# A change to a kernel

A Trainium2 kernel in raw Bass. Each change is traced through the code before it is run; then its result is given, and at the end why.

## The inputs

From the reference program:

~~~python
D_MODEL = 1024
BATCH = 1
SEQ = 512
DEPTH = 2
N_MIXERS = 2
CONV_CHANNELS = D_MODEL
CONV_WIDTH = 31
HEAD_DIM = 64
HEADS_PER_GROUP = 4
DILATION_PAIRS = ((128, 1), (512, 4), (2048, 16))
N_GROUPS = len(DILATION_PAIRS)
N_HEADS = N_GROUPS * HEADS_PER_GROUP
D_ATTN = N_HEADS * HEAD_DIM
N_BUCKETS = 32
REL_MAX_DISTANCE = 2048
D_FF = -(-8 * D_MODEL // (3 * 256)) * 256
EPS = 1e-6
N_CONV_LAYERS = (DEPTH + 1) // 2
N_ATTN_LAYERS = DEPTH // 2
NEG_INF = -1e30
DEPTH_2 = 1
RET_HEADS = 8
DSA_HEADS = 8
RET_WIDTH = RET_HEADS * HEAD_DIM
DSA_WIDTH = DSA_HEADS * HEAD_DIM
MIX_WIDTH = RET_WIDTH + DSA_WIDTH
IDX_HEADS = 8
IDX_DIM = 64
TOPK_MAX = 256
RET_CHUNK = 128
Q_BLOCK = 128
D_FF_2 = 2816
CONV_WIDTH_2 = 3
ROPE_THETA = 10000.0
IN_SIZES = (RET_WIDTH, RET_WIDTH, RET_WIDTH, RET_WIDTH,
            DSA_WIDTH, HEAD_DIM, HEAD_DIM,
            IDX_HEADS * IDX_DIM, IDX_DIM, IDX_HEADS)
_drawn_inputs = setup_inputs
def setup_inputs(seed=0):
    out = dict(first_inputs(seed))
    for name, value in second_inputs(seed + 1).items():
        if name != "x":
            out[name + "_2"] = value
    return out
def setup_inputs(seed=0):
    import zlib
    import numpy as np
    out = dict(_drawn_inputs(seed))
    spreads = {}
    factors = {'conv_b_pw1': 2.685,
     'conv_ln_b': 3.103,
     'mix_norm_post_2': 3.507,
     'ffn_norm_pre_2': 3.483,
     'ffn_norm_post_2': 5.084,
     'conv_b_2': 7.058}
    for name, (base, spread) in spreads.items():
        noise = np.random.default_rng([zlib.crc32(name.encode()), seed]).standard_normal(out[name].shape)
        drawn = base * np.exp(spread * noise) if base else spread * noise
        out[name] = __import__('jax').numpy.asarray(drawn.astype(out[name].dtype))
    for name, factor in factors.items():
        out[name] = (out[name] * factor).astype(out[name].dtype)
    return out
~~~

## The kernel

This version passes the check below. Parts that the changes do not touch are left out, as marked.

~~~python
import concourse.bass as bass
from concourse import mybir
from concourse.alu_op_type import AluOpType as ALU
from contextlib import ExitStack
F32 = mybir.dt.float32
F32R = mybir.dt.float32r
ACT = mybir.ActivationFunctionType
AX = mybir.AxisListType
P = 128
SEQ = 512
D_MODEL = 1024
DT = D_MODEL // P
CONV_WIDTH = 31
FF_TILES = 22
FF_HALF = FF_TILES // 2
EPS = 1e-6
COLS = 256
UNIT_K = FF_HALF
FIRST_COLS = DT // 2 * COLS
LAYERS = [("pw1", 8, 8), ("pw2", 4, 8),
          ("gu0a", 11, 8), ("dn0a", 4, 11), ("gu0b", 11, 8), ("dn0b", 4, 11),
          ("qkv", 9, 8), ("wo", 4, 6),
# ... lines 23 to 29 stand in the diff
RET_HEADS = 8
VECS = [("norm_mix0", 8), ("norm_mix1", 8), ("norm_ffn0", 8), ("norm_ffn1", 8), ("final", 8),
        ("b_pw1", 16), ("w_dw", CONV_WIDTH * 8), ("b_dw", 8), ("ln_g", 8), ("ln_b", 8), ("b_pw2", 8),
        ("mix_pre", 8), ("mix_post", 8), ("ffn_pre", 8), ("ffn_post", 8), ("conv3_w", 3 * 44), ("conv3_b", 44), ("masks", 8),
        ("ret_zeta", RET_HEADS), ("ret_carry", RET_HEADS // 2)]
MIX0, FFN0, MIX1, FFN1, FINAL, MIX_POST, FFN_PRE, FFN_POST = range(8)
X_BASE = {FFN0: 0, MIX1: 8, FFN1: 16, FINAL: 24, FFN_PRE: 40}
H_BASE = {MIX0: 0, FFN0: 8, MIX1: 16, FFN1: 24, FINAL: 32, FFN_PRE: 40}
Y_BASE = {MIX_POST: 0, FFN_POST: 8}
SS_ADDS = [4, 7, 7, 7, 7, 5, 7, 5]
POOL_LAST = 2
LN_PAIR = 4
LN_SUMS = [m for m in range(DT) if m != LN_PAIR + 1]
TOKEN_NORMS = [MIX0, MIX_POST, FFN_PRE, FFN_POST]
COPIED_NORMS = [FFN_PRE, FFN_POST]
SS_BASE = [sum(SS_ADDS[:n]) for n in range(8)]
HALF_TOKENS = SEQ // 2
HD = 64
GROUP_HEADS = 4
BUCKETS = 32
NEG = -1e30
DIAG = 384
TOPK = 128
PE_TILES = [(4, 0), (6, 10)]
PE_TAPS = [(m, t) for m, t0 in PE_TILES for t in range(t0, CONV_WIDTH)]
PE_ENDS = [n + 1 for n, (m, t) in enumerate(PE_TAPS) if t == CONV_WIDTH - 1]
DVE_TILES = [(0, 8, CONV_WIDTH), (2, 0, CONV_WIDTH), (3, 0, CONV_WIDTH), (6, 0, 10), (7, 0, CONV_WIDTH)]
DVE_TAPS = [12] * 7
POOL_TILES = [(0, 8), (1, CONV_WIDTH), (5, CONV_WIDTH)]
POOL_STEPS = [(m, t) for m, end in POOL_TILES for t in range(end + (end == CONV_WIDTH))]
POOL_ENDS = [len([x for x in POOL_STEPS if x[0] <= m]) for m, end in POOL_TILES]
SCALED = [n for n, (m, t) in enumerate(POOL_STEPS) if t >= (1 if m == 0 else 2) and t < CONV_WIDTH]
CHUNK, CHUNK_BUFS = 6, 4
CHUNKS = (len(PE_TAPS) + CHUNK - 1) // CHUNK
# ... lines 64 to 114 left out
        self.name, self.n, self.kt, self.base = name, n, kt, base
# ... lines 116 to 143 left out
def build(nc, a, out):
    layers, base = {}, 0
# ... lines 146 to 150 left out
    of_unit = [l for l in order for _ in range(l.n)]
    by_blocks = [layers[name].base + j for name in KINDS for j, kind in enumerate(KINDS[name]) if kind == "S"]
# ... lines 153 to 156 left out
    ctx = ExitStack()
    with ctx:
# ... lines 159 to 200 left out
        T_g = sb("T_g", [P, SEQ])
        T_u = sb("T_u", [P, SEQ])
# ... lines 203 to 213 left out
        E_hi = [sb(f"E_hi{k}", [P, 4, QUARTER], F32R, at=e_at[k]) for k in range(4)]
        E_lo = [sb(f"E_lo{k}", [P, 4, QUARTER], F32R, at=e_at[k] + 4096) for k in range(4)]
        EZ = [sb(f"EZ{k}", [P, 4, QUARTER], at=e_at[k] + 4096) for k in range(4)]
# ... lines 217 to 255 left out
        ISC = sb("ISC", [P, 3, SEQ], at=arena + 59392)
        LEFT = sb("LEFT", [P, 3, SEQ], at=arena + 59392)
        SSUM2 = sb("SSUM2", [P, SEQ], at=arena + 61440)
        SQ2 = sb("SQ2", [P, 2, SEQ], at=arena + 63488)
        WK = sb("WK", [P, SEQ], at=arena + 65536)
        AV = sb("AV", [P, 4, HD], at=arena + 67584)
        LEFT0 = sb("LEFT0", [P, P], at=arena + 68608)
        IW = sb("IW", [P, 4, 8], at=arena + 69632)
        TOP8 = sb("TOP8", [P, 8], at=arena + 69760)
        NEGMAX = sb("NEGMAX", [P, 2, 2], at=arena + 69824)
        DEN = sb("DEN", [P, 2, 2], at=arena + 69856)
        RDEN = sb("RDEN", [P, 2, 2], at=arena + 69888)
        A2 = [sb(f"A2{i}", [P, SEQ], at=tail(i)) for i in range(2)]
        RF = sb("RF", [P, SEQ], at=tail(4))
        XI = sb("XI", [P, RET_HEADS // 2, P], at=xi_at)
        KT = sb("KT", [P, 3, P], at=xi_at + 2048)
        STATE = sb("STATE", [P, 3, HD], at=tail(0) + 2048)
        QX = [sb(f"QX{i}", [P, 3, P], at=tail(5) + 1536 * i) for i in range(2)]
        TS = [sb(f"TS{i}", [P, SEQ], at=tail(2 + i)) for i in range(2)]
        TAP = [SQ[:, 0, :], SQ[:, 1, :], STD[:], T_hid[:], T_u[:], R[:]]
        TAP += [sb(f"TAP{i}", [P, SEQ], at=arena + 32256 + 2048 * i)[:] for i in range(5)]
        CV2 = sb("CV2", [P, SEQ], at=arena + 32256 + 2048 * 5)
        GATE = [T_act, T_g]
        ZERO = sb("ZERO", [P, SEQ], at=arena + 26112)
        UP_hi = sb("UP_hi", [P, 2, PADDED], F32R, at=arena + 17408)
        UP_lo = sb("UP_lo", [P, 2, PADDED], F32R, at=arena + 21760)
        D_hi = [sb(f"D_hi{i}", [P, CHUNK, P], F32R, at=tail(i)) for i in range(3)]
        D_hi.append(sb("D_hi3", [P, CHUNK, P], F32R, at=arena + 26112))
        D_lo = [sb(f"D_lo{i}", [P, CHUNK, P], F32R, at=tail(3 + i)) for i in range(3)]
        D_lo.append(sb("D_lo3", [P, CHUNK, P], F32R, at=arena + 26112 + 3072))
        tap_hi = sb("tap_hi", [P, CONV_WIDTH * DT], F32R, at=arena + 68352)
        tap_lo = sb("tap_lo", [P, CONV_WIDTH * DT], F32R, at=arena + 69344)
        T4 = [T_g, T_u, T_act, T_hid]
        LN_SQ = [SQ[:, 0, :], SQ[:, 1, :], T_u[:], T_act[:]]
# ... lines 290 to 296 stand in the diff
            if isinstance(j, At):
                return vecs[:, bass.ds(j.v(1, o), 1)]
            return vecs[:, o + j:o + j + 1]
        ident, ones, headsum, later = (cmat[:, i, :] for i in range(4))
        def behind(L, u):
            return int(u.parity != L.base % 2)
        def raw_block(b, s, n):
            return W_raw[b][:, 0:DT * COLS].rearrange("p (k s n c) -> p k s n c", s=2, n=2, c=P)[:, :, s, n, :]
        def raw_front(b):
            return W_raw[b][:, 0:DT * COLS].rearrange("p (k s n c) -> p s k n c", s=2, n=2, c=P)[:, :, :, 0, :]
        def front(w):
            return w[:, 0:2 * BLOCK].rearrange("p (s k c) -> p s k c", s=2, c=P)
# ... lines 309 to 316 stand in the diff
            return raw_in[u % 2], 16 * (u // 2) + 16
        def row_stat(kind, t, i, blk, n):
            h = 2 * (t % 2) + i
            if t < 2:
                return ST[:, 0, kind, :].rearrange("p (b h) -> p b h", h=4)[:, blk:blk + n, h:h + 1].rearrange("p b o -> p (b o)")
            return MD[:, t // 2 - 1, blk:blk + n, 4 * kind + h:4 * kind + h + 1].rearrange("p b o -> p (b o)")
        def part(q):
            return slice(q * HALF_TOKENS, (q + 1) * HALF_TOKENS)
        def tokens(ap, blk):
            return ap[:, blk * P:(blk + 1) * P]
        DILATION = (1, 4, 16)
        def permuted(ap, g):
            return ap.rearrange("p (r i) -> p i r", r=DILATION[g]) if g else ap
        def by_step(ap, g):
            return ap.rearrange("p (i r) -> p i r", r=DILATION[g]) if g else ap
        def unpermuted(ap, g):
            if g == 0:
                return ap
            if g == 1:
                return ap.rearrange("p (i b) -> p b i", b=4)
            return ap.rearrange("p (i r) -> p r i", r=16)
        def blocked(ap, g):
            if g == 0:
                return ap
            return ap.rearrange("p (b i) -> p b i", b=4 if g == 1 else 16)
        JOBS = dilated_jobs()
        def sem(name):
            return ctx.enter_context(nc.semaphore(name))
        x_in = [sem(f"x_in{i}") for i in range(4)]
        vec_in = sem("vec_in")
        const2_in = sem("const2_in")
        const_in = sem("const_in")
        eps_set = sem("eps_set")
        raw_in = [sem(f"raw_in{b}") for b in range(2)]
# ... lines 351 to 356 left out
        acc_free = sem("acc_free")
        glu_made = acc_free
# ... lines 359 to 385 left out
        xc_sq = sem("xc_sq")
# ... lines 387 to 393 left out
        x_half = sem("x_half")
# ... lines 395 to 485 left out
        u_lo = sem("u_lo")
        diag_made = sem("diag_made")
        conv_pe = sem("conv_pe")
# ... lines 489 to 496 left out
        gate_summed, SUMMED0 = xc_made, DT + 1
# ... lines 498 to 506 left out
        block = ctx.enter_context(nc.Block())
        gu_base = {f"gu{l}{h}": 22 * l + 11 * k for l in range(3) for k, h in enumerate("ab")}
        @block.sync
        def _(sp):
            def load(L, src, j):
                u = j.plus(L.base)
                b = u.parity
                if u.i is not None or u.c >= 2:
                    if u.i is None and u.c - 2 in by_blocks:
                        sp.wait_ge(slot_lo, SLOT0 + 3 * by_blocks.index(u.c - 2) + 3)
# ... lines 517 to 520 left out
            def swap_kv():
                for i, dst in enumerate((KK, II)):
                    sp.wait_ge(raw_made, i + 1)
                    for lo in (0, HD):
                        sp.dma_start(dst[lo:lo + HD, :], A2[i][0:HD, :]).then_inc(kv_in[i], 16)
                        for q in range(2):
                            sp.dma_start(TSK[lo + 32 * q:lo + 32 * q + 32, i, :],
# ... lines 528 to 549 left out
            for k, L in enumerate(order):
# ... lines 551 to 579 left out
                if L.name in KINDS:
# ... lines 581 to 594 left out
        def _(pe):
# ... lines 596 to 625 left out
            def unit(L, j, x_hi, x_lo, ready=None, between=None, beside_second=None):
                u = j.plus(L.base)
                pe.wait_ge(w_lo, u.v(1, 1))
                if u.i is not None or u.c >= 2:
                    pe.wait_ge(acc_free, u.v(1, -1))
# ... lines 631 to 680 left out
            def last_unit(L):
                u = L.base + L.n - 1
                pe.wait_ge(w_lo, u + 1)
                pe.wait_ge(acc_free, u - 1)
                for q in range(2):
                    if q:
                        pe.wait_ge(acc_free, u)
# ... lines 688 to 717 left out
            def bias_products():
# ... lines 719 to 721 left out
                pe.wait_ge(acc_free, layers["pw2"].base)
# ... lines 723 to 759 left out
            for j in range(1, L.n):
                pe.wait_ge(w_lo, j + 1)
                if j >= 2:
                    pe.wait_ge(acc_free, j - 1)
# ... lines 764 to 772 left out
            pe.wait_ge(acc_free, L.n)
# ... lines 774 to 794 left out
            def three_units(L):
                pe.wait_ge(w_lo, L.base + 2)
                pe.wait_ge(acc_free, L.base)
# ... lines 798 to 827 left out
            def block_product(L, b, i, k, first, last):
                dst = quarters(L, b)[(0, 1, 2, 0, 1, 0, 3)[i]]
# ... lines 830 to 837 left out
                else:
                    m, half = 2 * k + (i in (2, 4)), i == 4
                    cols = slice(QUARTER * half, QUARTER * half + QUARTER)
# ... lines 841 to 845 left out
            def block_unit(L, j, l):
                u = L.base + j
                b, s = u % 2, by_blocks.index(u)
                pe.wait_ge(w_lo, u + 1)
                pe.wait_ge(acc_free, u - 1)
# ... lines 851 to 866 left out
            def mixed(l, name, norm=None):
                L = layers[name]
                for j in range(L.n):
                    if kind(L, j) == "S":
# ... lines 871 to 875 left out
            def feed_forward(l, norm):
                if f"gu{l}a" in KINDS:
# ... lines 878 to 905 left out
            def dilated_scores(n):
# ... lines 907 to 910 left out
                for blk, c, w, keys in blks:
                    for i in range(2):
                        lo = HD * i
                        k = VQK[lo:lo + HD, 12 + t, :]
                        k = k[:, P * keys[0]:P * (keys[-1] + 1)] if t < 2 else tokens(k, blk)
                        last = nc.tensor.matmul(S_BANK[i][:, c:c + w], tokens(VQK[lo:lo + HD, 6 + t, :], blk), k,
# ... lines 917 to 931 left out
            def dilated_values(n):
# ... lines 933 to 938 left out
                for x, (blk, c, key) in enumerate(ch):
                    first = x == 0 or ch[x - 1][0] != blk
                    end = x + 1 == len(ch) or ch[x + 1][0] != blk
                    for i in range(2):
                        lo = HD * i
                        last = nc.tensor.matmul(PV_BANK[lo:lo + HD, blk * P:(blk + 1) * P], VT[:, t, key, lo:lo + HD],
# ... lines 945 to 981 left out
            for j in range(1, L.n):
                u = L.base + j
                pe.wait_ge(w_lo, u + 1)
                if j == 1:
                    pe.wait_ge(acc_free, u - 1)
# ... lines 987 to 1021 left out
            def index_scores(p):
# ... lines 1023 to 1029 left out
                for i in range(2):
                    lo, w = HD * i, P * (b + 1)
                    nc.tensor.matmul(AUX[(2 * p + i) % 4][:, 0:w], IQ[lo:lo + HD, t, b * P:(b + 1) * P],
                                     II[lo:lo + HD, 0:w], start=True, stop=True).then_inc(idx_ps, 1)
# ... lines 1034 to 1080 left out
            def ret_states(t):
                pe.wait_ge(ret_taken, RET_STEPS * t + 2)
                pe.wait_ge(rv_tok, 2 if t < 2 else 4)
                for b in range(3):
                    for i in range(2):
                        lo, c = HD * i, HD * (2 * t + i)
                        last = nc.tensor.matmul(RS_BANK[1][lo:lo + HD, HD * b:HD * (b + 1)], KT[:, b, lo:lo + HD],
                                                RVT[:, b, c:c + HD], start=True, stop=True)
                last.then_inc(ret_ps, 1)
            def ret_scores(t):
                pe.wait_ge(rope_made, (11, 12, 15, 16)[t])
                pe.wait_ge(ret_taken, RET_STEPS * t + 5)
                for b in range(4):
                    for i in range(2):
                        lo = HD * i
                        last = nc.tensor.matmul(tokens(RS_BANK[i], b), RQK[lo:lo + HD, 4 + t, P * b:P * (b + 1)],
                                                RQK[lo:lo + HD, t, P * b:P * (b + 1)], start=True, stop=True)
                        if b == 3:
                            last.then_inc(ret_ps, 1)
            def ret_values(t):
# ... lines 1101 to 1103 left out
                for b in range(4):
                    for i in range(2):
                        lo, c = HD * i, HD * (2 * t + i)
                        nc.tensor.matmul(RO_BANK[lo:lo + HD, P * b:P * (b + 1)], RVT[:, b, c:c + HD], tokens(A2[i], b),
                                         start=(b == 0), stop=False)
                pe.wait_ge(qx_made, t + 1)
                for b in range(1, 4):
                    for i in range(2):
                        lo = HD * i
                        last = nc.tensor.matmul(RO_BANK[lo:lo + HD, P * b:P * (b + 1)], STATE[lo:lo + HD, b - 1, :],
                                                QX[t % 2][lo:lo + HD, b - 1, :], start=False, stop=(b == 3))
# ... lines 1115 to 1165 left out
            for j in range(1, L.n):
                u = L.base + j
                pe.wait_ge(w_lo, u + 1)
                if j == 1:
                    pe.wait_ge(acc_free, u - 1)
# ... lines 1171 to 1174 left out
                        pe.wait_ge(inp_taken, 2 * (j - 1) + half + 1)
                    if (j, half) == (12, 1):
                        pe.wait_ge(a_e, 32)
                    for k in range(L.kt):
                        last = product(u % 2, L, half, k, H_hi, H_lo, INP_BANKS[j][half])
                        if k == L.kt - 1:
                            last.then_inc(acc_ready, 1)
                        beside(SLOTS * j + 8 * half + k)
            L = layers["wout"]
            pe.wait_ge(w_lo, L.base + 1)
            pe.wait_ge(inp_taken, 25)
            for k in (4, 5, 6, 7, 0, 1, 2, 3):
                if k < 4:
                    pe.wait_ge(m_lo_made, k + 1)
                else:
                    pe.wait_ge(a_lo_made, k - 3)
                for half in range(2):
                    last = product(L.base % 2, L, half, k, H_hi, H_lo, first=4, last=3)
                    if k == 3:
                        last.then_inc(acc_ready, 1)
            steps(pe, L.n, lambda j: None if j.i is None and j.c == 0 else unit(L, j, H_hi, H_lo), first=1)
            u = L.base + L.n - 1
            pe.wait_ge(acc_free, u)
            idle_products(PS[2 * ((u + 1) % 2)], 1)
            token_sum(MIX_POST)
            pe.wait_ge(r_made, MIX_POST + 1)
            token_spread(AUX[1], r_ps)
            idle_products(PS[2 * ((u + 1) % 2)], 3)
            feed_forward(2, FFN_PRE)
            last_unit(layers["dn2b"])
            last_sum(1)
            last_spread(1)
        def split_hi(act, L, j):
# ... lines 1208 to 1213 stand in the diff
            n = min(L.kt, DT) * COLS
            act.wait_ge(raw_in[b], u.half(16, 16))
            if u.i is not None or u.c >= 2:
                act.wait_ge(acc_ready, u.v(2, -2))
            i = nc.scalar.activation(W_hi[b][:, 0:n], W_raw[b][:, 0:n], ACT.Copy)
            if L.kt > DT:
                i = nc.scalar.activation(W_hi_tail[behind(L, u)][:], W_raw[b][:, n:n + TAIL], ACT.Copy)
            i.then_inc(w_hi, 1)
        def front_of(act, u):
            act.wait_ge(*raw_of(u))
            act.wait_ge(acc_ready, 2 * u - 2)
            nc.scalar.activation(front(W_hi[u % 2]), raw_front(u % 2), ACT.Copy).then_inc(front_hi, 1)
        def front_sums(act, u):
            b = u % 2
            act.wait_ge(sums_made, SUMS0 + 4 * by_blocks.index(u) + 2)
            nc.scalar.activation(W_hi[b][:, 2 * BLOCK:4 * BLOCK], W_sum[b][:, 2 * BLOCK:4 * BLOCK], ACT.Copy).then_inc(w_hi, 1)
        def slots_of(act, u):
            s, L = by_blocks.index(u), of_unit[u]
            act.wait_ge(acc_ready, max(2 * L.base, 2 * by_blocks[s - 1] + 2 if s else 0))
            for i in range(2):
                act.wait_ge(sums_made, SUMS0 + 4 * s + 3 + i)
                nc.scalar.activation(SLOT_hi[i][:], (SUM4[L.base % 2], SUM3)[i][:], ACT.Copy).then_inc(slot_hi, 1)
            nc.scalar.activation(blocked4(SLOT_hi[2][:]), raw_block(u % 2, 1, 1), ACT.Copy).then_inc(slot_hi, 1)
        @block.scalar
        def _(act):
            act.dma_start(X[:, 2:4, :], a["x"][:, 2:4, :]).then_inc(x_in[1], 16)
            act.dma_start(cmat[:, 0:2, :], a["cmat"][:, 0:2, :]).then_inc(const_in, 16)
            act.dma_start(X[:, 6:8, :], a["x"][:, 6:8, :]).then_inc(x_in[3], 16)
            act.wait_ge(eps_set, 2)
            warms = [0]
            def warm_table(function):
                if warms[0]:
                    act.wait_ge(warmed, warms[0])
# ... lines 1247 to 1295 left out
            for m in range(DT):
# ... lines 1297 to 1301 left out
                if m == 5:
                    hi_of(act, At(1), of_unit[1])
# ... lines 1304 to 1414 left out
            def last_hi(part):
                u = At(layers["wout"].base + layers["wout"].n + 1)
                n = of_unit[u.c].kt * COLS // 2
# ... lines 1418 to 1420 left out
                cols = slice(part * n, part * n + n)
# ... lines 1422 to 1441 left out
                        h_hi(norm, gain, At(m))
                        square(norm, At(m))
                    if j:
                        pair(j - 1, l)
                    even(norm, gain, j, l)
            def mixed_steps(name, l, norm=None):
                L, q0 = layers[name], gu_base[name]
                def silu(j):
                    act.wait_ge(gate_in, q0 + j + 1)
                    nc.scalar.activation(T_act[:], T_g[:], ACT.Silu).then_inc(gate_act, 1)
                def up_out(j):
                    u = L.base + j
                    act.wait_ge(acc_ready, 2 * u + 2)
                    nc.scalar.activation(T_u[:], PS[2 * (u % 2) + 1][:], ACT.Copy).then_inc(acc_free, 1)
                def weights(j, end=False):
                    if kind(L, j) == "P":
                        split_hi(act, L, At(j - 2))
                def take(j, i, dst):
                    u = L.base + j
                    s = by_blocks.index(u)
                    act.wait_ge(*((part_made, PART0 + 5 * s + (1, 2, 4)[i]) if i < 3 else (acc_ready, 2 * u + 1)))
                    nc.scalar.activation(dst, quarters(L, u % 2)[i == 1], ACT.Copy).then_inc(part_taken, 1)
                for j in range(L.n):
                    u = L.base + j
                    last, this, then = (kind(L, j + n) for n in (-1, 0, 1))
                    first = norm is not None and j == 0
                    second = norm is not None and j == 1
                    if first:
                        continue
                    if second:
                        std(norm)
                        weights(2)
                        silu(0)
# ... lines 1475 to 1486 stand in the diff
                    if this == "S":
                        take(j, 1, T_u[:, QUARTER:SEQ])
                    if then == "S":
                        front_sums(act, u + 1)
                    elif j and not second:
                        weights(j + 1)
                    if this == "S":
                        take(j, 2, T_g[:, QUARTER:SEQ])
                        take(j, 3, T_u[:, 0:QUARTER])
                    silu(j)
                    if this == "P" and then == "S":
                        slots_of(act, u + 1)
                up_out(L.n - 1)
                weights(L.n + 1)
                hid_hi(At(L.n - 1), q0)
            pair_steps("pw2", FFN0, "norm_ffn0", 0)
            mixed_steps("gu0a", 0, FFN0)
            add_steps("dn0a")
            mixed_steps("gu0b", 0)
            add_steps("dn0b", MIX1, "norm_mix1")
            L = layers["qkv"]
            def load_bias():
                act.wait_ge(scr_out, 16)
                t = bias_scratch.tensor
                def diagonals(h, rows, n):
                    return bass.AP(t, h * DIAG + rows - 1, [[12 * DIAG - 1, rows], [DIAG, GROUP_HEADS], [1, n]])
                act.dma_start(B0[:], diagonals(0, P, 2 * P)).then_inc(bias_in, 16)
                act.dma_start(B1[:], diagonals(4, P, P)).then_inc(bias_in, 16)
                act.wait_ge(pads_set, 3)
                for r in range(4):
                    act.dma_start(B2[32 * r:32 * r + 32, :, 32 * r:32 * r + 32], diagonals(8, 32, 32)).then_inc(bias_in, 16)
            def take_values(t):
                act.wait_ge(v_t, t + 1)
# ... lines 1520 to 1567 left out
            mixed_steps("gu1a", 1, FFN1)
            add_steps("dn1a")
            mixed_steps("gu1b", 1)
# ... lines 1571 to 1631 left out
            def keys_by_token(t):
# ... lines 1633 to 1636 left out
                for i in range(2):
                    lo = HD * i
                    nc.scalar.activation(KT[:, :, lo:lo + HD], PS[5][:, 0:3 * P].rearrange("p (b n) -> p b n", b=3)[:, :, lo:lo + HD],
# ... lines 1640 to 1720 left out
            def conv_gate_steps(name, j0, norm=None):
                L, q0 = layers[name], gu_base[name]
                def step(j):
# ... lines 1724 to 1731 left out
                    for i, y in enumerate((T_g, T_u)):
# ... lines 1733 to 1736 left out
                    nc.scalar.activation(T_act[:], T_g[:], ACT.Silu).then_inc(gate_act, 1)
# ... lines 1738 to 1893 left out
                                        XI[:, t:t + 1, :].to_broadcast([P, 3, P]), ALU.mult).then_inc(qx_made, 1)
            for j in ROPE_UNITS[3:]:
                rope(j)
                if INP_KINDS[j] == "rq":
                    for t in ((0, 1), (2, 3))[j == 9]:
                        queries_carried(t)
            add_squares(MIX_POST)
            for m in range(DT):
                add_square(FFN_PRE, At(m))
            nc.gpsimd.memset(GP[:, :, 0:2], 0.0).then_inc(pads_set, 1)
            add_squares(FFN_POST)
            for q in range(2):
                pool.wait_ge(r_copied, COPIED_NORMS.index(FFN_POST) + 1 + q)
                for i in range(POOL_LAST):
                    m, n = DT - POOL_LAST + i, POOL_LAST * q + i
                    pool.wait_ge(act_scaled, len(SCALED) + n + 1)
                    nc.gpsimd.tensor_tensor(Y[:, m, part(q)], Y[:, m, part(q)], R[:, part(q)], ALU.mult).then_inc(pool_tap, 1)
                    pool.wait_ge(pool_tap, len(POOL_STEPS) + n + 1)
                    nc.gpsimd.tensor_tensor(X[:, m, part(q)], X[:, m, part(q)], Y[:, m, part(q)], ALU.add).then_inc(x_pool, 1)
        @block.vector
        def _(dve):
            def h_lo(n, gain, m):
                dve.wait_ge(h_hi_made, m.v(1, H_BASE[n] + 1))
                dst = H_lo[:, bass.ds(m.v(), 1), :].rearrange("p o n -> p (o n)")
                hi = H_hi[:, bass.ds(m.v(), 1), :].rearrange("p o n -> p (o n)").bitcast(F32)
                src = X[:, bass.ds(m.v(), 1), :].rearrange("p o n -> p (o n)")
                scale = vec(gain, m) if gain is not None else FG[:, bass.ds(m.v(), 1)]
                nc.vector.scalar_tensor_tensor(out=dst, in0=src, scalar=scale, in1=hi, op0=ALU.mult,
                                               op1=ALU.subtract).then_inc(h_lo_made, 1)
            def rms(n):
                dve.wait_ge(std_made, n + 1)
                nc.vector.reciprocal(R[:], STD[:]).then_inc(r_made, 1)
                dve.wait_ge(r_made, n + 1)
            def split_lo(L, j):
# ... lines 1928 to 1933 stand in the diff
                n = min(L.kt, DT) * COLS
                dve.wait_ge(w_hi, u.v(1, 1))
                i = nc.vector.tensor_tensor(W_lo[b][:, 0:n], W_raw[b][:, 0:n], W_hi[b][:, 0:n].bitcast(F32), ALU.subtract)
                if L.kt > DT:
                    t = behind(L, u)
                    i = nc.vector.tensor_tensor(W_lo_tail[t][:], W_raw[b][:, n:n + TAIL], W_hi_tail[t][:].bitcast(F32), ALU.subtract)
                i.then_inc(w_lo, 1)
            def first_sums(u):
                b, n = u % 2, 4 * by_blocks.index(u)
                dve.wait_ge(*raw_of(u))
                dve.wait_ge(acc_ready, 2 * u - 2)
                one, two = (blocked4(W_sum[b][:, BLOCK * i:BLOCK * (i + 1)]) for i in (2, 3))
                nc.vector.tensor_tensor(one, raw_block(b, 0, 1), raw_block(b, 1, 1), ALU.add).then_inc(sums_made, 1)
                dve.wait_ge(sums_made, SUMS0 + n + 1)
                nc.vector.tensor_tensor(two, one, raw_block(b, 0, 0), ALU.subtract).then_inc(sums_made, 1)
            def other_sums(u):
                b, n = u % 2, 4 * by_blocks.index(u)
                two = blocked4(W_sum[b][:, 3 * BLOCK:4 * BLOCK])
                dve.wait_ge(sums_made, SUMS0 + n + 2)
                nc.vector.tensor_tensor(blocked4(SUM4[of_unit[u].base % 2][:]), raw_block(b, 1, 0), two, ALU.subtract).then_inc(sums_made, 1)
                nc.vector.tensor_tensor(blocked4(SUM3[:]), raw_block(b, 0, 0), raw_block(b, 0, 1), ALU.subtract).then_inc(sums_made, 1)
            def front_of(u):
                b = u % 2
                dve.wait_ge(front_hi, FRONT0 + by_blocks.index(u) + 1)
                nc.vector.tensor_tensor(front(W_lo[b]), raw_front(b), front(W_hi[b]).bitcast(F32), ALU.subtract)
            def front_sums(u):
                b = u % 2
                dve.wait_ge(w_hi, u + 1)
                dve.wait_ge(sums_made, SUMS0 + 4 * by_blocks.index(u) + 3)
                nc.vector.tensor_tensor(W_lo[b][:, 2 * BLOCK:4 * BLOCK], W_sum[b][:, 2 * BLOCK:4 * BLOCK],
                                        W_hi[b][:, 2 * BLOCK:4 * BLOCK].bitcast(F32), ALU.subtract).then_inc(w_lo, 1)
            def slots_of(u):
                b, s = u % 2, by_blocks.index(u)
                for i in range(2):
                    dve.wait_ge(slot_hi, SLOT_HI0 + 3 * s + i + 1)
                    nc.vector.tensor_tensor(SLOT_lo[i][:], (SUM4[of_unit[u].base % 2], SUM3)[i][:], SLOT_hi[i][:].bitcast(F32),
                                            ALU.subtract).then_inc(slot_lo, 1)
                dve.wait_ge(slot_hi, SLOT_HI0 + 3 * s + 3)
                nc.vector.tensor_tensor(blocked4(SLOT_lo[2][:]), raw_block(b, 1, 1), blocked4(SLOT_hi[2][:]).bitcast(F32),
                                        ALU.subtract).then_inc(slot_lo, 1)
# ... lines 1974 to 2002 left out
            lo_of(At(1), of_unit[1])
# ... lines 2004 to 2065 left out
            nc.vector.reciprocal(T_g[:], STD[:]).then_inc(ln_r, 1)
            dve.wait_ge(ln_r, 1)
            def ln_scale(m):
                nc.vector.tensor_tensor(CV[:, m, :], CV[:, m, :], T_g[:], ALU.mult).then_inc(ln_scaled, 1)
# ... lines 2070 to 2078 left out
            def add_steps(name, x0, norm=None, gain=None, bias=None):
                L = layers[name]
                def step(j):
                    u = j.plus(L.base)
                    b = u.parity
                    for half in range(2):
# ... lines 2085 to 2087 left out
                        if name in scaled:
                            n = 8 * scaled.index(name) + m.c
                            t = (T_g, T_u)[half]
# ... lines 2091 to 2098 left out
                        i.then_inc(x_ready, 1) if x0 is not None else i.then_inc(x_half, 1)
                    if x0 is not None:
                        dve.wait_ge(x_ready, j.v(2, x0 + 2))
                    else:
                        dve.wait_ge(x_half, j.v(2, (0 if name == "dn0a" else 8) + 2))
                    nc.vector.sem_inc(acc_free, 1)
# ... lines 2105 to 2109 left out
            def differences(norm, gain, p, l):
                n = 4 * (4 * l + p)
                one, two = slice(0, QUARTER), slice(QUARTER, SEQ)
                z, x, scale, e = ZB[p % 2], X[:, 2 * p + 1, :], vec(gain, 2 * p + 1), EZ[p]
                dve.wait_ge(z_made, Z0 + 4 * l + p + 1)
                nc.vector.tensor_tensor(e[:, 0, :], z[:, two], z[:, one], ALU.subtract).then_inc(diff_made, 1)
                nc.vector.scalar_tensor_tensor(out=e[:, 2, :], in0=x[:, two], scalar=scale, in1=z[:, two], op0=ALU.mult,
                                               op1=ALU.subtract).then_inc(diff_made, 1)
                dve.wait_ge(diff_made, DIFF0 + n + 1)
                nc.vector.scalar_tensor_tensor(out=e[:, 1, :], in0=x[:, two], scalar=scale, in1=e[:, 0, :], op0=ALU.mult,
                                               op1=ALU.subtract).then_inc(diff_made, 1)
                dve.wait_ge(diff_made, DIFF0 + n + 3)
                nc.vector.scalar_tensor_tensor(out=e[:, 3, :], in0=x[:, one], scalar=scale, in1=e[:, 1, :], op0=ALU.mult,
                                               op1=ALU.subtract).then_inc(diff_made, 1)
            def pair(p, l):
                dve.wait_ge(pair_hi, PAIR_HI0 + 4 * l + p + 1)
                nc.vector.tensor_tensor(E_lo[p][:], EZ[p][:], E_hi[p][:].bitcast(F32), ALU.subtract).then_inc(pair_lo, 1)
            def pair_steps(name, x0, norm, gain, l, bias=None):
                L = layers[name]
                for j in range(L.n):
                    u = L.base + j
                    if j:
                        differences(norm, gain, j - 1, l)
                    for half in range(2):
                        m = 2 * j + half
                        dve.wait_ge(acc_ready, 2 * u + half + 1)
                        x = X[:, m, :]
                        if bias is None:
                            i = nc.vector.tensor_tensor(x, x, PS[2 * (u % 2) + half][:], ALU.add)
                        else:
                            i = nc.vector.scalar_tensor_tensor(out=x, in0=PS[2 * (u % 2) + half][:], scalar=vec(bias, At(m)),
                                                               in1=x, op0=ALU.add, op1=ALU.add)
                        i.then_inc(x_ready, 1)
                    dve.wait_ge(x_ready, x0 + 2 * j + 2)
                    nc.vector.sem_inc(acc_free, 1)
                    for half in range(2):
                        h_lo(norm, gain, At(2 * j + half))
                    split_lo(L, At(j))
                    if j:
# ... lines 2149 to 2176 stand in the diff
                    nc.vector.tensor_tensor(T_hid[:], T_u[:], T_act[:], ALU.mult).then_inc(hid_made, 1)
                def hid_lo(j):
                    dve.wait_ge(hid_hi_made, q0 + j + 1)
                    nc.vector.tensor_tensor(HID_lo[:, j, :], T_hid[:], HID_hi[:, j, :].bitcast(F32),
                                            ALU.subtract).then_inc(hid_lo_made, 1)
                    dve.wait_ge(hid_lo_made, q0 + j + 1)
                def weights(j):
                    if kind(L, j) == "P":
                        split_lo(L, At(j - 2))
                for j in range(L.n):
                    u = L.base + j
                    last, this, then = (kind(L, j + n) for n in (-1, 0, 1))
                    second = norm is not None and j == 1
                    if norm is not None and j == 0:
                        continue
                    if second:
                        rms(norm)
                        gate(0)
                        differences(norm, gain, 3, l)
# ... lines 2196 to 2205 stand in the diff
                        hid_lo(j - 1)
                    if then == "S":
                        front_of(u + 1)
                        other_sums(u + 1)
                        front_sums(u + 1)
                    elif j and not second:
                        weights(j + 1)
                    if second:
                        pair(3, l)
                    gate(j)
                    if this == "P" and then == "S":
                        slots_of(u + 1)
                hid(L.n - 1)
                weights(L.n + 1)
                hid_lo(L.n - 1)
            def hidden(L, j, q0, lo=True):
                dve.wait_ge(gate_act, j.v(1, 8 + q0 + 1))
                nc.vector.tensor_tensor(T_hid[:], T_u[:], T_act[:], ALU.mult).then_inc(hid_made, 1)
                if lo:
                    split_lo(L, j)
                dve.wait_ge(hid_hi_made, j.v(1, q0 + 1))
                k = bass.ds(j.v(), 1)
                hi = HID_hi[:, k, :].rearrange("p o n -> p (o n)").bitcast(F32)
                nc.vector.tensor_tensor(HID_lo[:, k, :].rearrange("p o n -> p (o n)"), T_hid[:], hi,
                                        ALU.subtract).then_inc(hid_lo_made, 1)
                dve.wait_ge(hid_lo_made, j.v(1, q0 + 1))
            pair_steps("pw2", 0, FFN0, "norm_ffn0", 0, bias="b_pw2")
            mixed_steps("gu0a", 0, FFN0, "norm_ffn0")
            add_steps("dn0a", None)
            mixed_steps("gu0b", 0)
            add_steps("dn0b", 8, MIX1, "norm_mix1")
            L = layers["qkv"]
            def taken_qkv(j, half):
                kind, g = QKV_UNITS[j]
# ... lines 2240 to 2243 left out
                if half:
                    dve.wait_ge(qkv_made, 2 * j + 2)
                    nc.vector.sem_inc(acc_free, 1)
# ... lines 2247 to 2363 left out
            mixed_steps("gu1a", 1, FFN1, "norm_ffn1")
            add_steps("dn1a", None)
            mixed_steps("gu1b", 1)
# ... lines 2367 to 2369 left out
            def taken(j, half):
# ... lines 2371 to 2390 left out
                if half:
                    dve.wait_ge(inp_taken, 2 * j + 2)
                    nc.vector.sem_inc(acc_free, 1)
# ... lines 2394 to 2538 left out
            def y_steps(name, y0, add):
                L = layers[name]
                def step(j):
                    u = j.plus(L.base)
                    for half in range(2):
# ... lines 2544 to 2551 left out
                        i.then_inc(x_half, 1) if y0 is None else i.then_inc(y_ready, 1)
                    if y0 is None:
                        dve.wait_ge(x_half, j.v(2, 16 + 2))
                    else:
                        dve.wait_ge(y_ready, j.v(2, y0 + 2))
                    nc.vector.sem_inc(acc_free, 1)
# ... lines 2558 to 2571 left out
            def last_lo(part):
                u = At(layers["wout"].base + layers["wout"].n + 1)
                n = of_unit[u.c].kt * COLS // 2
                dve.wait_ge((w_half, w_hi)[part], (2, u.c + 1)[part])
                cols = slice(part * n, part * n + n)
# ... lines 2577 to 2602 left out
            def conv_gate_steps(name, j0, norm=None):
                L, q0 = layers[name], gu_base[name]
                q = q0 - 44
                def step(j):
# ... lines 2607 to 2621 left out
                    nc.vector.sem_inc(acc_free, 1)
                    for i, y in enumerate((T_g, T_u)):
# ... lines 2624 to 2626 left out
                    for i, y in enumerate((T_g, T_u)):
# ... lines 2628 to 2761 left out
~~~

## The check

Each version is built for the chip and then run in the instruction-level simulator with its race detector on. The run must end, and the outputs must be finite and agree with the reference within bounds. A version can fail by a data race, a semaphore race, a deadlock, NaN or inf, wrong values, a read of memory that it has not written, or a refusal by the build. The simulator fills memory that was never written with NaN and refuses most reads of bytes that still belong to an earlier tile. The race detector takes semaphore waits and drains, with what follows from them, as order. Queue order serves between TensorE's matmuls and transposes, except in the row-tile case below; on another engine it does not order a compute instruction's write after an earlier compute instruction's read, whatever the distance. It also counts as data races, when nothing orders them, two engines on one PSUM bank and 32-partition quadrant, reads included; two matmuls from different row tiles of one tiling mode into one bank and quadrant; and two Pool instructions in which different Q7 cores both read or both write the same 16 partitions, the cores being counted from each operand's start partition. A wait on an engine's compute instruction covers its earlier compute instructions. Most reads of SBUF or PSUM bytes last written under another tensor's name are refused, padding included.

## Change 1, to the kernel above

~~~diff
--- before.py
+++ after.py
@@ -23,7 +23,7 @@
           ("gu1a", 11, 8), ("dn1a", 4, 11), ("gu1b", 11, 8), ("dn1b", 4, 11),
           ("inp", 13, 8), ("wout", 4, 8),
           ("gu2a", 11, 8), ("dn2a", 4, 11), ("gu2b", 11, 8), ("dn2b", 4, 11)]
-KINDS = {"gu0a": "PPPSSSPSSSP", "gu0b": "PPSSSPSSSSP", "gu1a": "PPPSSSPSSSP", "gu1b": "PPSSSPSSSSP"}
+KINDS = {"gu0a": "PPPSSSSSSSP", "gu0b": "SSSSSSSSSSP", "gu1a": "PPPSSSSSSSP", "gu1b": "SSSSSSSSSSP"}
 QUARTER = SEQ // 2
 BLOCK = 4 * P
 PARTS = 7
@@ -290,7 +290,8 @@
         FIRST_SQ = [SSUM[:], SQ[:, 0, :], SQ[:, 1, :], T_g[:], T_u[:], T_act[:], T_hid[:], R[:]]
         bias_scratch = nc.dram_tensor("bias_scratch", (P, 12, DIAG), F32, kind="Internal").ap()
         bias_rows = nc.dram_tensor("bias_rows", (12, DIAG), F32, kind="Internal").ap()
-        PS = [ctx.enter_context(nc.psum_tensor(f"PS{i}", [P, SEQ], F32)) for i in range(8)]
+        PSUM = ctx.enter_context(nc.psum_tensor("PSUM", [P, 8, SEQ], F32))
+        PS = [PSUM[:, i, :] for i in range(8)]
         AUX = PS[4:8]
         def vec(name, j, n=1):
             o = vec_at[name]
@@ -309,8 +310,11 @@
         def blocked4(ap):
             return ap.rearrange("p (k c) -> p k c", c=P)
         def quarters(L, b):
-            a = PS[6:8] if b == L.base % 2 else (PS[5], PS[4])
-            return [x[:, 0:QUARTER] for x in (PS[2 * b], PS[2 * b + 1], a[0], a[1])]
+            x = 6 if b == L.base % 2 else 4
+            return [PSUM[:, i, 0:QUARTER] for i in (x + 1, 2 * b + 1, 2 * b, x)]
+        def two_quarters(L, b, i):
+            lo = (2 * b, 6 if b == L.base % 2 else 4)[i]
+            return PSUM[:, lo:lo + 2, 0:QUARTER]
         def kind(L, j):
             return KINDS[L.name][j] if 0 <= j < L.n else "P"
         def raw_of(u):
@@ -1208,6 +1212,11 @@
             u = j.plus(L.base + 2)
             if u.i is None and u.c >= units:
                 return
+            if u.i is None and u.c in by_blocks:
+                if u.c == of_unit[u.c].base:
+                    front_of(act, u.c)
+                    front_sums(act, u.c)
+                return
             hi_of(act, u, L if u.i is not None else of_unit[u.c])
         def hi_of(act, u, L):
             b = u.parity
@@ -1475,12 +1484,14 @@
                         pair(3, l)
                     if j and last == "P":
                         up_out(j - 1)
-                    if this == "S" and last == "S":
+                    if this == "S" and (last == "S" or j == 0):
                         slots_of(act, u)
                     if then == "S":
                         front_of(act, u + 1)
                     if this == "S":
                         act.wait_ge(gate_act, 8 + q0 + j)
+                        if j == 0:
+                            act.wait_ge(x_half, 8 * l + 8)
                         take(j, 0, T_g[:, 0:QUARTER])
                     if j:
                         hid_hi(At(j - 1), q0)
@@ -1928,6 +1939,13 @@
                 u = j.plus(L.base + 2)
                 if u.i is None and u.c >= units:
                     return
+                if u.i is None and u.c in by_blocks:
+                    if u.c == of_unit[u.c].base:
+                        first_sums(u.c)
+                        front_of(u.c)
+                        other_sums(u.c)
+                        front_sums(u.c)
+                    return
                 lo_of(u, L if u.i is not None else of_unit[u.c])
             def lo_of(u, L):
                 b = u.parity
@@ -2149,28 +2167,26 @@
                         pair(j - 1, l)
             def mixed_steps(name, l, norm=None, gain=None):
                 L, q0 = layers[name], gu_base[name]
-                one, two = slice(0, QUARTER), slice(QUARTER, SEQ)
+                def halves(t):
+                    return t[:].rearrange("p (h n) -> p h n", h=2)
                 def gate(j):
                     u = L.base + j
                     if kind(L, j) == "P":
                         dve.wait_ge(acc_ready, 2 * u + 1)
                         nc.vector.tensor_tensor(T_g[:], PS[2 * (u % 2)][:], R[:], ALU.mult).then_inc(gate_in, 1)
                         return
-                    s, q = by_blocks.index(u), quarters(L, u % 2)
+                    s = by_blocks.index(u)
                     dve.wait_ge(part_made, PART0 + 5 * s + 5)
                     dve.wait_ge(part_taken, TAKEN0 + 4 * s + 3)
-                    nc.vector.tensor_tensor(T_g[:, one], T_g[:, one], q[2], ALU.add).then_inc(gate_summed, 1)
-                    nc.vector.tensor_tensor(T_g[:, two], T_g[:, two], q[1], ALU.add).then_inc(gate_summed, 1)
-                    dve.wait_ge(gate_summed, SUMMED0 + 3 * s + 2)
+                    nc.vector.tensor_tensor(halves(T_g), halves(T_g), two_quarters(L, u % 2, 0), ALU.add).then_inc(gate_summed, 1)
+                    dve.wait_ge(gate_summed, SUMMED0 + s + 1)
                     nc.vector.tensor_tensor(T_g[:], T_g[:], R[:], ALU.mult).then_inc(gate_in, 1)
                 def up(j):
                     u = L.base + j
-                    s, q = by_blocks.index(u), quarters(L, u % 2)
+                    s = by_blocks.index(u)
                     dve.wait_ge(part_taken, TAKEN0 + 4 * s + 4)
-                    nc.vector.tensor_tensor(T_u[:, two], T_u[:, two], q[0], ALU.add).then_inc(gate_summed, 1)
                     dve.wait_ge(acc_ready, 2 * u + 2)
-                    dve.wait_ge(gate_summed, SUMMED0 + 3 * s + 3)
-                    nc.vector.tensor_tensor(T_u[:, one], T_u[:, one], q[3], ALU.add).then_inc(acc_free, 1)
+                    nc.vector.tensor_tensor(halves(T_u), halves(T_u), two_quarters(L, u % 2, 1), ALU.add).then_inc(acc_free, 1)
                 def hid(j):
                     dve.wait_ge(gate_act, 8 + q0 + j + 1)
                     dve.wait_ge(acc_free, L.base + j + 1)
@@ -2196,10 +2212,10 @@
                         weights(2)
                     if last == "S":
                         up(j - 1)
-                        if this == "S":
-                            slots_of(u)
                     if j:
                         hid(j - 1)
+                    if this == "S" and (last == "S" or j == 0):
+                        slots_of(u)
                     if then == "S":
                         first_sums(u + 1)
                     if j:
~~~

### Trace

1. The diff, hunk by hunk.
 - KINDS: gu0a/gu1a get S at j=3..9; gu0b/gu1b get S at j=0..9. Only j=10 is P there.
 - One `PSUM` tensor [P,8,512] replaces eight; `PS[i]` become slices of it.
 - `quarters`: q0..q3 become banks (x+1, 2b+1, 2b, x). `two_quarters` is new.
 - ACT and DVE `split_hi`/`split_lo`: an S unit at a layer's base gets its front and sums there; any other S unit returns.
 - ACT `mixed_steps`: `slots_of` also at j=0, and a wait on `x_half`.
 - DVE `gate`/`up`: two adds merged into one each; `gate_summed` falls from 3 to 1 per S unit.
 - DVE `slots_of` moves behind `hid(j - 1)`.

2. Bases from LAYERS: pw1 0, pw2 8, gu0a 12, dn0a 23, gu0b 27, dn0b 38, qkv 42, wo 51, gu1a 55, dn1a 66, gu1b 70, dn1b 81. `by_blocks` holds 7+10+7+10 = 34 units, ascending, because KINDS is written in that order. Every index s moves with it.

3. PSUM space: 8 × 512 × 4 = 16 KiB per partition, exactly the eight banks as before. `PSUM[:, i, 0:QUARTER]` is a [P,256] slice inside one bank, so each matmul target stays within a bank.

4. Do the merged adds pair the right quarters? Formerly T_g's first half took q2 and its second q1. Now `two_quarters(…,0)` starts at 2b: first half bank 2b = q2, second bank 2b+1 = q1. T_u formerly took q3 first and q0 second; now it starts at x: bank x = q3, bank x+1 = q0. Both agree. `halves` is [P,2,256] against a [P,2,256] PSUM slice. The Trainium skill's VectorE scalar-operand page gives the two-tensor instruction three 3-D patterns, and only one input is in PSUM.

5. Does the two-bank gate read meet a PE write? `(0, 1, 2, 0, 1, 0, 3)[i]` puts products 2 and 4 into q2 and q1; products 5 and 6 go to q0 and q3. `gate` waits `part_made, PART0 + 5 * s + 5`, the fifth part, so PE then has only banks x+1 and x left. ACT's last take reads q0 = x+1, away from 2b and 2b+1. `up` reads x and x+1 after `part_taken … + 4` and `acc_ready, 2 * u + 2`: ACT has left q0 and PE has finished. The next unit has the other parity and hence the other four banks. The PSUM page's collision rule is by bank and quadrant, and these accesses satisfy it.

6. Bank reuse. Unit 27: b=1, base odd, x=6, banks 2,3,6,7. Unit 28: banks 0,1,4,5. gu0a's last S units, 20 and 21, used x=6 and x=4. `block_unit` waits `acc_free, u - 1`: for 27 that is 26, well past `up` of unit 20 (21) and unit 21 (22). Bank x+1 is now the first written, but it was already one of the unit's four banks.

7. The new split calls. dn0a has four units; j=2 gives u=27, j=3 gives 28. Could j=2 carry a loop variable and skip the branch? `hi_of(act, u, L if u.i is not None …)` takes the same layer's shape, so a looped j must keep j+2 inside the layer; j=2 and 3 are therefore constants. At j=2 ACT runs front_of and front_sums for 27; at j=3 it returns. Unit 28 is made in `mixed_steps` j=0, where `then == "S"`. So w_hi and w_lo still rise once per unit, in order.

8. Deadlock at dn0a j=2? ACT `front_of` waits `acc_ready, 2 * u - 2` = 52, the end of unit 25. DVE `first_sums` waits the same and raises sums_made by two; ACT `front_sums` needs that +2. DVE `front_of` needs front_hi, which ACT raised first. DVE `front_sums` needs w_hi 28 from ACT and its own third sum. PE's unit 26 depends on w_lo 27 from j=1. The graph has no cycle.

9. gu0b j=0. ACT: `slots_of(27)` waits acc_ready max(54, 44) = 54 and sums +3, +4, made in step 7. `front_of(28)` waits 54. take 0 waits gate_act 8+11 = 19 (gu0a's eleven silus after 8) and `x_half, 8 * l + 8` = 8, dn0a's eight halves; for l=1 it is 16, matching y_steps' later base 16. DVE: slots_of(27), first_sums(28), front_of, other_sums, front_sums, gate(0). Other_sums(28) overwrites SUM3 only after slots_of(27), whose DVE reads have no own-queue order for a write, so something else must order them. `front_sums` does not help, coming later. `front_of(28)` waits front_hi from ACT, which says nothing of DVE's reads.

10. That point needs more. Formerly consecutive S units ran slots_of(u), first_sums, front_of, other_sums(u+1). In first_sums(u+1), `one` is followed by `dve.wait_ge(sums_made, SUMS0 + n + 1)`, which waits on a DVE instruction issued after slots_of(u). A wait on an engine's compute instruction covers its earlier compute instructions, so the SUM3 and SUM4 reads are complete. The suspicion of step 9 closes there, for every S pair.

11. Moved DVE slots_of: `hid(j - 1)` waits gate_act from silu(j-1), which ACT issued in the previous trip, and acc_free from `up`. ACT's later `hid_hi` needs hid_made, now earlier. PE's unit u gets SLOT_lo a little later but no one ahead of it waits on that unit's end. Middle trip j=5: up(4), hid(4), slots(32), fronts of 33, gate(5). Order is consistent on both engines.

12. T_g and T_u at j=0: T_u's earlier reader hid(10) of gu0a was met by ACT's `hid_hi`; dn0a uses, if any, end before x_half 8. Later trips: take 1 follows hid_hi(j-1). The last trip, j=10, is P: up(9) on DVE, gate(10), then ACT silu and up_out(10), so acc_free 37 precedes 38.

13. gate_summed: one increment per S, wait `SUMMED0 + s + 1`. In gate, the multiply waits for that sum. `up` no longer increments it; `hid` waits `acc_free, L.base + j + 1`, raised by the merged add. The counts fit.

14. Raw weights: the load of u=29 waits slot_lo of 27 by `u.c - 2 in by_blocks`; that final SLOT_lo ends all raw reads of 27. j=9 was S in both versions, so the exit into dn0b is unchanged.

15. W_sum, SUM3 and SUM4 are now first written while unit 26 may run. Their addresses are in left-out lines. W_sum is indexed by b=1, whose unit 25 has ended by acc_ready 52. SLOT writes wait for 2*L.base. The printed lines show no overlap for SUM3 and SUM4.

16. Weighing: no fault follows from printed lines. The riskiest new accesses are the two-bank reads, closed by `dve.wait_ge(part_made, PART0 + 5 * s + 5)` and `acc_ready, 2 * u + 2`, and the early sums, closed by `acc_ready, 2 * u - 2` as far as W_sum goes. What remains is hidden placement of SUM3/SUM4 and hidden later uses of shared semaphores, chiefly as a race. The forecast is a pass.

Verdict before the run: it passes the check (chance of passing: 76 in 100).

### Result

The version passed the check. It also gave the right result on a Trainium2 chip.

## Why change 1 passed

A near version failed with a data race:

~~~text
RaceCondition: Single-core race (core 0)
WRITE(T_g_81) without proper synchronization with prior op READ(T_g_81) which is DVE instruction #382, but this WRITE is only synchronized with DVE instructions through #380.
Prior Instruction I-14223 : DVE TensorTensor wait:S[u_lo]>=9 out=[dt.float32@X_49_set+3072:[[4096, 128], [1, 512]]] in=[dt.float32@X_49_set+3072:[[4096, 128], [1, 512]], dt.float32@T_g_81_set:[[512, 128], [1, 512]]] op=AluOpType.add  update:S[x_half]++1
[cut]
~~~

From that version to this one:

~~~diff
--- before.py
+++ after.py
@@ -1491,4 +1491,6 @@
                     if this == "S":
                         act.wait_ge(gate_act, 8 + q0 + j)
+                        if j == 0:
+                            act.wait_ge(x_half, 8 * l + 8)
                         take(j, 0, T_g[:, 0:QUARTER])
                     if j:
~~~

The place that could most easily have broken is `take(j, 0, T_g[:, 0:QUARTER])` at j=0. Before the change, unit 0 of gu0b and gu1b was P, so T_g's first writer there was DVE's `gate`, behind `dve.wait_ge(x_half, ...)` in `add_steps`. As S, its first writer is ACT. The preceding down layer still reads T_g: `t = (T_g, T_u)[half]`.

The line that keeps it right is `act.wait_ge(x_half, 8 * l + 8)`. dn0a raises `x_half` to 2·3+2 = 8 and dn1a to 16, equal to the waits for l=0 and l=1.

The near version lacks that line. Its message names the prior read: a DVE add into X at element 3072, 3072/512 = 6, so m=6, half 0, which uses T_g, `update:S[x_half]++1`. The write was ordered through DVE #380, the read is #382. The writer is not named; it is likely this `take`. The m=7 add, the eighth increment, uses T_u, so the wait for 8 also covers the later T_u takes; a T_u race was not run.

The deciding rule comes from the check: outside TensorE's own queue, an access is ordered by semaphore waits and drains, with what follows from them. `gate_act`, the products and the early sums do not cover those last adds.

The trace in hindsight. The forecast was right. Steps 9 and 12 decided it: step 9 matched `x_half` 8 and 16 to the down layers, and step 12 used 8 to end dn0a's uses of T_g and T_u. Step 12 left the use open ("if any"); the near version's message shows such a read. Step 16 did not name this access as the riskiest and ranked the two-bank reads and early sums above it. Step 7 inferred that j=2 and 3 are constants, since `steps` is left out; step 15 could not see where SUM3 and SUM4 lie, and step 12 leaned on the unprinted `hid_hi`. The simulator pass settles those doubts for the simulator, and the chip run gave the right result.

To carry over. When a change makes a different engine the first writer of a reused scratch tile at a layer's start, find the preceding layer's last reads of that tile and check that the new writer is ordered after them: by a wait on the semaphore those reads raise, at a count that covers the last of them, or by another wait from which their completion follows.
